# Sample attention: values product computed per head pair in four 32-row output tiles, with a narrower head selection on the vector engine

A Trainium2 kernel in raw Bass, reviewed for correctness before it was run.

## The reference

~~~python
import math
import numpy as np
import jax, jax.numpy as jnp
from jax import lax
D_MODEL = 1024
BATCH = 1
SEQ = 2048
DEPTH = 1
DEC_BATCH = 8
DEC_SEQ = 16
PAST_LEN = 1024
CHUNK = 64
Q_BLOCK = 128
FOX_DIM = 64
FOX_HEADS = (D_MODEL // 2) // FOX_DIM
FOX_WIDTH = FOX_HEADS * FOX_DIM
GDN_DK = 128
GDN_DV = 128
GDN_HEADS = (D_MODEL // 2) // GDN_DV
GDN_QK = GDN_HEADS * GDN_DK
GDN_WIDTH = GDN_HEADS * GDN_DV
GDN_CONV_CH = 2 * GDN_QK + GDN_WIDTH
GDN_CONV = 4
MIX_WIDTH = FOX_WIDTH + GDN_WIDTH
D_FF = ((8 * D_MODEL // 3 + 127) // 128) * 128
FFN_CONV = 3
N_IN = 3 * FOX_WIDTH + FOX_HEADS + GDN_CONV_CH + 2 * GDN_HEADS + GDN_WIDTH
EPS = 1e-6
kernel_name = 'hybrid_fox_gdn_convffn_stream_step'
def rmsnorm(x, w):
    xf = x.astype(jnp.float32)
    y = xf * lax.rsqrt(jnp.mean(xf * xf, axis=-1, keepdims=True) + EPS)
    return (y * w.astype(jnp.float32)).astype(x.dtype)
def l2norm(x):
    xf = x.astype(jnp.float32)
    return xf * lax.rsqrt(jnp.sum(xf * xf, axis=-1, keepdims=True) + EPS)
def causal_dwconv(x_hist, w):
    width = w.shape[0]
    T = x_hist.shape[1] - (width - 1)
    acc = x_hist[:, 0:T] * w[0]
    for i in range(1, width):
        acc = acc + x_hist[:, i:i + T] * w[i]
    return acc
def fox_block(qi, cq, qpos, k, v, ck):
    scale = FOX_DIM ** -0.5
    logits = jnp.einsum('bqhd,bkhd->bhqk', qi, k, preferred_element_type=jnp.float32) * scale
    logits = logits + cq[..., :, None] - ck[..., None, :]
    mask = jnp.arange(k.shape[1])[None, :] <= qpos[:, None]
    logits = jnp.where(mask, logits, -jnp.inf)
    p = jax.nn.softmax(logits, axis=-1).astype(v.dtype)
    return jnp.einsum('bhqk,bkhd->bqhd', p, v)
def fox_prompt(q, k, v, logf):
    B, S, H, D = q.shape
    nb = S // Q_BLOCK
    c = jnp.cumsum(logf, axis=1).transpose(0, 2, 1)
    qb = q.reshape(B, nb, Q_BLOCK, H, D).transpose(1, 0, 2, 3, 4)
    cqb = c.reshape(B, H, nb, Q_BLOCK).transpose(2, 0, 1, 3)
    posb = jnp.arange(S).reshape(nb, Q_BLOCK)
    o = lax.map(lambda a: fox_block(a[0], a[1], a[2], k, v, c), (qb, cqb, posb))
    return o.transpose(1, 0, 2, 3, 4).reshape(B, S, H * D)
def gdn_chunked(q, k, v, g, beta, s0, chunk):
    B, T, H, DK = q.shape
    DV = v.shape[-1]
    n = T // chunk
    def blocks(a):
        return a.reshape(B, n, chunk, H, a.shape[-1]).transpose(1, 0, 3, 2, 4)
    qc, kc, vc = blocks(q), blocks(k), blocks(v)
    gc = g.reshape(B, n, chunk, H).transpose(1, 0, 3, 2)
    bc = beta.reshape(B, n, chunk, H).transpose(1, 0, 3, 2)
    G = jnp.cumsum(gc, axis=-1)
    incl = jnp.tril(jnp.ones((chunk, chunk), dtype=bool))
    strict = jnp.tril(jnp.ones((chunk, chunk), dtype=bool), -1)
    decay = jnp.exp(jnp.where(incl, G[..., :, None] - G[..., None, :], -jnp.inf))
    kb = kc * bc[..., None]
    L = jnp.where(strict, jnp.einsum('nbhid,nbhjd->nbhij', kb, kc) * decay, 0.0)
    eye = jnp.eye(chunk, dtype=jnp.float32)
    rhs = jnp.concatenate([vc * bc[..., None], kb * jnp.exp(G)[..., None]], axis=-1)
    sol = lax.linalg.triangular_solve(eye + L, rhs, left_side=True, lower=True)
    u, w = sol[..., :DV], sol[..., DV:]
    a_qk = jnp.einsum('nbhid,nbhjd->nbhij', qc, kc) * decay
    def step(S, xs):
        qi, ki, Gi, ui, wi, ai = xs
        delta = ui - jnp.einsum('bhck,bhkv->bhcv', wi, S)
        o = (jnp.einsum('bhck,bhkv->bhcv', qi * jnp.exp(Gi)[..., None], S)
             + jnp.einsum('bhij,bhjv->bhiv', ai, delta))
        g_last = Gi[..., -1:]
        S = (S * jnp.exp(g_last)[..., None]
             + jnp.einsum('bhck,bhcv->bhkv', ki * jnp.exp(g_last - Gi)[..., None], delta))
        return S, o
    s_final, o = lax.scan(step, s0, (qc, kc, G, u, w, a_qk))
    o = o.transpose(1, 0, 3, 2, 4).reshape(B, T, H, DV)
    return o, s_final
def hybrid_layer(x, fox_past, gdn_conv_hist, gdn_state, ffn_conv_hist,
                 w_in, b_fox_f, gdn_conv_w, gdn_a_log, gdn_dt_bias, gdn_norm_w, w_o,
                 norm_mix_w, norm_ffn_w, w_up, ffn_conv_w, ffn_conv_b, w_down):
    f32 = jnp.float32
    B, T, _ = x.shape
    xn = rmsnorm(x, norm_mix_w)
    proj = jnp.einsum('btd,de->bte', xn, w_in)
    sizes = (FOX_WIDTH, FOX_WIDTH, FOX_WIDTH, FOX_HEADS, GDN_CONV_CH, GDN_HEADS, GDN_HEADS, GDN_WIDTH)
    idx = np.cumsum(sizes)[:-1].tolist()
    fq, fk, fv, ff, gqkv, ga, gb, gz = jnp.split(proj, idx, axis=-1)
    q = fq.reshape(B, T, FOX_HEADS, FOX_DIM)
    k = fk.reshape(B, T, FOX_HEADS, FOX_DIM)
    v = fv.reshape(B, T, FOX_HEADS, FOX_DIM)
    logf = jax.nn.log_sigmoid(ff.astype(f32) + b_fox_f.astype(f32))
    if fox_past is None:
        o_fox = fox_prompt(q, k, v, logf)
    else:
        k_past, v_past, logf_past = fox_past
        P = k_past.shape[1]
        k_all = jnp.concatenate([k_past.astype(k.dtype), k], axis=1)
        v_all = jnp.concatenate([v_past.astype(v.dtype), v], axis=1)
        c = jnp.cumsum(jnp.concatenate([logf_past.astype(f32), logf], axis=1), axis=1).transpose(0, 2, 1)
        o_fox = fox_block(q, c[:, :, P:], P + jnp.arange(T), k_all, v_all, c).reshape(B, T, FOX_WIDTH)
    hist = jnp.concatenate([gdn_conv_hist.astype(gqkv.dtype), gqkv], axis=1)
    new_gdn_conv = hist[:, T:]
    qkv = jax.nn.silu(causal_dwconv(hist, gdn_conv_w))
    gq, gk, gv = jnp.split(qkv, [GDN_QK, 2 * GDN_QK], axis=-1)
    qd = l2norm(gq.reshape(B, T, GDN_HEADS, GDN_DK)) * (GDN_DK ** -0.5)
    kd = l2norm(gk.reshape(B, T, GDN_HEADS, GDN_DK))
    vd = gv.reshape(B, T, GDN_HEADS, GDN_DV).astype(f32)
    g = -jnp.exp(gdn_a_log.astype(f32)) * jax.nn.softplus(ga.astype(f32) + gdn_dt_bias.astype(f32))
    beta = jax.nn.sigmoid(gb.astype(f32))
    o_gdn, new_gdn_state = gdn_chunked(qd, kd, vd, g, beta, gdn_state.astype(f32), min(CHUNK, T))
    z = jax.nn.silu(gz.astype(f32)).reshape(B, T, GDN_HEADS, GDN_DV)
    o_gdn = (rmsnorm(o_gdn, gdn_norm_w) * z).reshape(B, T, GDN_WIDTH)
    mix = jnp.concatenate([o_fox.astype(x.dtype), o_gdn.astype(x.dtype)], axis=-1)
    h = x + jnp.einsum('bte,ed->btd', mix, w_o)
    hn = rmsnorm(h, norm_ffn_w)
    up = jnp.einsum('btd,df->btf', hn, w_up)
    uhist = jnp.concatenate([ffn_conv_hist.astype(up.dtype), up], axis=1)
    new_ffn_conv = uhist[:, T:]
    uc = causal_dwconv(uhist, ffn_conv_w) + ffn_conv_b
    gate, val = jnp.split(uc, 2, axis=-1)
    h = h + jnp.einsum('btf,fd->btd', jax.nn.silu(gate) * val, w_down)
    return h, (k, v, logf, new_gdn_state, new_gdn_conv, new_ffn_conv)
def setup_inputs(seed: int = 0) -> dict:
    key = jax.random.key(seed)
    ks = jax.random.split(key, 24)
    f32 = jnp.float32
    def nrm(k, shape, s):
        return s * jax.random.normal(k, shape, f32)
    x_prompt = nrm(ks[0], (BATCH, SEQ, D_MODEL), 1.0)
    x_sample = nrm(ks[1], (DEC_BATCH, DEC_SEQ, D_MODEL), 1.0)
    cache_fox_k = nrm(ks[2], (DEPTH, DEC_BATCH, PAST_LEN, FOX_HEADS, FOX_DIM), 1.0)
    cache_fox_v = nrm(ks[3], (DEPTH, DEC_BATCH, PAST_LEN, FOX_HEADS, FOX_DIM), 1.0)
    cache_fox_logf = jax.nn.log_sigmoid(3.0 + nrm(ks[4], (DEPTH, DEC_BATCH, PAST_LEN, FOX_HEADS), 0.5))
    state_gdn = nrm(ks[5], (DEPTH, DEC_BATCH, GDN_HEADS, GDN_DK, GDN_DV), 0.3)
    state_gdn_conv = nrm(ks[6], (DEPTH, DEC_BATCH, GDN_CONV - 1, GDN_CONV_CH), 1.0)
    state_ffn_conv = nrm(ks[7], (DEPTH, DEC_BATCH, FFN_CONV - 1, 2 * D_FF), 1.0)
    w_in = nrm(ks[8], (DEPTH, D_MODEL, N_IN), D_MODEL ** -0.5)
    b_fox_f = 3.0 + nrm(ks[9], (DEPTH, FOX_HEADS), 0.5)
    gdn_conv_w = nrm(ks[10], (DEPTH, GDN_CONV, GDN_CONV_CH), GDN_CONV ** -0.5)
    gdn_a_log = jnp.log(jax.random.uniform(ks[11], (DEPTH, GDN_HEADS), f32, 1.0, 16.0))
    dt = jnp.exp(jax.random.uniform(ks[12], (DEPTH, GDN_HEADS), f32, math.log(1e-3), math.log(1e-1)))
    gdn_dt_bias = dt + jnp.log(-jnp.expm1(-dt))
    gdn_norm_w = 1.0 + nrm(ks[13], (DEPTH, GDN_DV), 0.02)
    w_o = nrm(ks[14], (DEPTH, MIX_WIDTH, D_MODEL), MIX_WIDTH ** -0.5)
    norm_mix_w = 1.0 + nrm(ks[15], (DEPTH, D_MODEL), 0.02)
    norm_ffn_w = 1.0 + nrm(ks[16], (DEPTH, D_MODEL), 0.02)
    w_up = nrm(ks[17], (DEPTH, D_MODEL, 2 * D_FF), D_MODEL ** -0.5)
    ffn_conv_w = nrm(ks[18], (DEPTH, FFN_CONV, 2 * D_FF), FFN_CONV ** -0.5)
    ffn_conv_b = nrm(ks[19], (DEPTH, 2 * D_FF), 0.01)
    w_down = nrm(ks[20], (DEPTH, D_FF, D_MODEL), D_FF ** -0.5)
    norm_final_w = 1.0 + nrm(ks[21], (D_MODEL,), 0.02)
    return {'x_prompt': x_prompt, 'x_sample': x_sample,
            'cache_fox_k': cache_fox_k, 'cache_fox_v': cache_fox_v, 'cache_fox_logf': cache_fox_logf,
            'state_gdn': state_gdn, 'state_gdn_conv': state_gdn_conv, 'state_ffn_conv': state_ffn_conv,
            'w_in': w_in, 'b_fox_f': b_fox_f, 'gdn_conv_w': gdn_conv_w, 'gdn_a_log': gdn_a_log,
            'gdn_dt_bias': gdn_dt_bias, 'gdn_norm_w': gdn_norm_w, 'w_o': w_o,
            'norm_mix_w': norm_mix_w, 'norm_ffn_w': norm_ffn_w, 'w_up': w_up,
            'ffn_conv_w': ffn_conv_w, 'ffn_conv_b': ffn_conv_b, 'w_down': w_down,
            'norm_final_w': norm_final_w}
def reference(x_prompt, x_sample, cache_fox_k, cache_fox_v, cache_fox_logf, state_gdn,
              state_gdn_conv, state_ffn_conv, w_in, b_fox_f, gdn_conv_w, gdn_a_log, gdn_dt_bias,
              gdn_norm_w, w_o, norm_mix_w, norm_ffn_w, w_up, ffn_conv_w, ffn_conv_b, w_down,
              norm_final_w):
    hp, hs = x_prompt, x_sample
    Bp = x_prompt.shape[0]
    sp_list, ss_list = [], []
    for l in range(DEPTH):
        lw = (w_in[l], b_fox_f[l], gdn_conv_w[l], gdn_a_log[l], gdn_dt_bias[l], gdn_norm_w[l], w_o[l],
              norm_mix_w[l], norm_ffn_w[l], w_up[l], ffn_conv_w[l], ffn_conv_b[l], w_down[l])
        hp, sp = hybrid_layer(
            hp, None,
            jnp.zeros((Bp, GDN_CONV - 1, GDN_CONV_CH), hp.dtype),
            jnp.zeros((Bp, GDN_HEADS, GDN_DK, GDN_DV), jnp.float32),
            jnp.zeros((Bp, FFN_CONV - 1, 2 * D_FF), hp.dtype), *lw)
        hs, ss = hybrid_layer(
            hs, (cache_fox_k[l], cache_fox_v[l], cache_fox_logf[l]),
            state_gdn_conv[l], state_gdn[l], state_ffn_conv[l], *lw)
        sp_list.append(sp)
        ss_list.append(ss)
    pk, pv, pf, ps, pc, pfc = [jnp.stack(a) for a in zip(*sp_list)]
    sk, sv, sf, sst, sc, sfc = [jnp.stack(a) for a in zip(*ss_list)]
    y_prompt = rmsnorm(hp, norm_final_w)
    y_sample = rmsnorm(hs, norm_final_w)
    return (y_prompt, y_sample, pk, pv, pf, ps, pc, pfc, sk, sv, sf, sst, sc, sfc)
_drawn_inputs = setup_inputs
def setup_inputs(seed=0):
    import zlib
    import numpy as np
    out = dict(_drawn_inputs(seed))
    spreads = {}
    factors = {'cache_fox_logf': 5.432,
     'gdn_norm_w': 6.299,
     'norm_ffn_w': 2.839,
     'ffn_conv_b': 8.0,
     'norm_final_w': 2.747}
    for name, (base, spread) in spreads.items():
        noise = np.random.default_rng([zlib.crc32(name.encode()), seed]).standard_normal(out[name].shape)
        drawn = base * np.exp(spread * noise) if base else spread * noise
        out[name] = __import__('jax').numpy.asarray(drawn.astype(out[name].dtype))
    for name, factor in factors.items():
        out[name] = (out[name] * factor).astype(out[name].dtype)
    return out
~~~

## The kernel before

This version passed the check below.

Parts that the change does not touch are left out, as marked.

~~~python
from contextlib import ExitStack
import concourse.bass as bass
from concourse import mybir
P = 128
NEG = -1e30
EPS = 1e-6
F32 = mybir.dt.float32
F32R = mybir.dt.float32r
ALU = mybir.AluOpType
ACT = mybir.ActivationFunctionType
AX = mybir.AxisListType
BANK = 512
class Phase:
    def __init__(self, nc, name):
        self.nc, self.name, self.sems, self.stack = nc, name, [], ExitStack()
    def sb(self, name, shape, dt=F32):
        return self.stack.enter_context(self.nc.sbuf_tensor(f"{self.name}_{name}", shape, dt))
    def sem(self, name):
        s = self.nc.alloc_semaphore(f"{self.name}_{name}")
        self.sems.append(s)
        return s
    def close(self):
# ... lines 23 to 25 left out
class Step:
    def __init__(self, eng, sem):
        self.eng, self.sem, self.n = eng, sem, 0
    def __call__(self, ins):
        self.n += 1
        ins.then_inc(self.sem, 1)
        self.eng.wait_ge(self.sem, self.n)
def spread(ap, shape):
    return ap.to_broadcast(list(shape))
def make_constants(nc, c, pool, step, later, upto):
    DB, DS = c["DB"], c["DS"]
# ... lines 37 to 84 left out
def project(nc, c, io, bank, ph):
    D, FW, FH, GC, GH, GW, CW = (c[k] for k in ("D", "FW", "FH", "GC", "GH", "GW", "CW"))
    DB, DS, SEQ, NT = c["DB"], c["DS"], c["SEQ"], c["NT"]
    KD, NCH, H3 = D // P, GC // P, CW - 1
    RS = DB * H3
    R = RS + H3
# ... lines 91 to 94 left out
    NS = FH + 2 * GH
    HB = KD // 2
    TOK = SEQ + P
# ... lines 98 to 103 left out
    NR = len(pieces)
    WW = max(b - a for a, b in pieces)
    NQ = FW // P
    weights = pieces + [(ch * P, (ch + 1) * P) for ch in range(NQ)] + [(off_g + ch * P, off_g + (ch + 1) * P) for ch in range(NCH)]
    NW = len(weights)
    CK = 436
    chunks = [(n * CK, CK, False) for n in range(4)] + [(4 * CK, TOK - 4 * CK, True)]
    NK = len(chunks)
    Q = NQ * NK
    assert Q % 2 == 0
    TP = SEQ - 4 * CK
    NB3 = 3
    NV = KD + CW * NCH
    RW = KD * WW
# ... lines 118 to 121 left out
    GAP = 2144
# ... lines 123 to 153 left out
    AHEAD = 6
    groups = [(0,)] + [(t, t + 1) for t in range(1, NT, 2)]
    group_of = {t: g for g, ts in enumerate(groups) for t in ts}
    LR = H3 + TP + DB * (H3 + DS)
# ... lines 158 to 178 left out
    HIST_TURNED = 2
# ... lines 180 to 212 left out
    def sync(sp, first_loads, first_tokens):
# ... lines 214 to 240 left out
        for p in range(NR):
            for t in range(NT):
# ... lines 243 to 246 left out
                skip = outs[p][2]
                sp.dma_start(rows_dst(p, t), rows[:, r % NB3, skip:skip + halves]).then_inc(rows_stored[r % NB3], 16)
                if t == (11 if p == 0 else 8):
                    load_w(p + 2)
# ... lines 251 to 358 left out
    def scalar(act):
# ... lines 360 to 380 left out
        def row_out(p, t):
# ... lines 382 to 388 left out
            func = ACT.Silu if outs[p][0] == "z" else ACT.Copy
            nc.scalar.activation(rows[:, r % NB3, 0:n], bank[:, 2 + r % 2, 0:n], func).then_inc(rows_out, 1)
        def channel_out(ch, n):
            i = ch * NK + n
# ... lines 393 to 504 left out
    def vector(dve, first_sums):
# ... lines 506 to 533 left out
        def gates():
            sh = [P, NT, NS]
            dve.wait_ge(gates_read, 2 * NT)
            nc.vector.tensor_tensor(gy[:], gy[:], spread(sign[:].unsqueeze(1), sh), ALU.mult).then_inc(gate_v, 1)
            dve.wait_ge(gate_v, 1)
            nc.vector.tensor_tensor(gy[:], gy[:], spread(shift[:].unsqueeze(1), sh), ALU.add).then_inc(gate_v, 1)
            dve.wait_ge(gate_v, 2)
            nc.vector.tensor_scalar(gpos[:], gy[:], 0.0, None, ALU.max).then_inc(gate_v, 1)
# ... lines 542 to 645 left out
class Delta:
    PERIOD = 72.0
    ROOTS = 1.6
    def __init__(self, ph, nc, c, io, bank, banks, r, early, prj):
        self.nc, self.c, self.io, self.bank, self.r, self.prj = nc, c, io, bank, r, prj
        GH, GC, DV, DB, SEQ = (c[k] for k in ("GH", "GC", "DV", "DB", "SEQ"))
# ... lines 652 to 712 left out
    def sync(self, sp):
        s, io, GH, NC = self.s, self.io, self.GH, self.NC
        DV, FW, DB = (self.c[k] for k in ("DV", "FW", "DB"))
# ... lines 716 to 748 left out
    def tensor(self, pe):
        s, c, GH = self.s, self.c, self.GH
        DB, DS = c["DB"], c["DS"]
# ... lines 752 to 768 left out
        def gate_sums(t):
# ... lines 770 to 777 left out
            mm.then_inc(s["gsum_mm"], 1)
        def pairs(t, r, lhsT, rhs, sem):
            for h in range(GH):
                mm = pe.matmul(self.at(t, r, h), lhsT[:, h, :], rhs[:, h, :], start=True, stop=True)
# ... lines 782 to 1012 left out
    def vector(self, dve):
# ... lines 1014 to 1018 left out
        for t in range(self.NC + 1):
# ... lines 1020 to 1029 left out
            dve.wait_ge(s["squares_ready"], 2 * t + 2)
            nc.vector.tensor_reduce(self.ss[:], self.sq[:], AX.X, ALU.add).then_inc(s["sumsq_ready"], 1)
            yield at + 6.0
            dve.wait_ge(s["tok_turned"], 3 * t + 3)
# ... lines 1034 to 1059 left out
            for n in range(1, self.levels(t)):
                l = self.level_at(t, n)
                yield l + 2.2
                dve.wait_ge(s["w_mm"], (self.LEVELS - 1) * t + n)
                tt(self.wn[:], self.heads(t, 1), spread(c["level"][n][:].unsqueeze(1), [P, GH, P]), V) \
                    .then_inc(s["w_ready"], 1)
                yield l + 4.8
# ... lines 1067 to 1075 left out
            if self.streams(t):
# ... lines 1077 to 1079 left out
                for b in range(2):
                    nc.vector.tensor_scalar(self.kd_b[:, b], self.kd[:], c["stream_rows"][:, b:b + 1], None, ALU.mult) \
                        .then_inc(s["kdb_ready"], 1)
            else:
# ... lines 1084 to 1089 left out
                dve.wait_ge(s["o_sq"], t + 1)
                nc.vector.tensor_reduce(self.so[:], self.osq[:], AX.X, ALU.add).then_inc(s["o_sum"], 1)
        t = self.NC
        end = self.last_at(t)
        for b in range(DB):
# ... lines 1095 to 1100 left out
            if b + 2 < DB:
                nc.vector.tensor_scalar(self.kd_b[:, b % 2], self.kd[:], c["stream_rows"][:, b + 2:b + 3], None,
                                        ALU.mult).then_inc(s["kdb_ready"], 1)
            if b == 1:
                dve.wait_ge(s["o_sq"], t + 1)
                nc.vector.tensor_reduce(self.so[:], self.osq[:], AX.X, ALU.add).then_inc(s["o_sum"], 1)
class Prompt:
    SPEED = 0.62
    LEAD = 9.5
    KC, KM = 66, 98
    def __init__(self, ph, nc, c, io, bank, banks, r, streams, early, prj):
        self.nc, self.c, self.io, self.bank, self.r, self.streams, self.prj = nc, c, io, bank, r, streams, prj
        self.rows, self.keys, self.out = banks[0:2], banks[2:4], banks[4]
        FH, FD, SEQ = (c[k] for k in ("FH", "FD", "SEQ"))
        NB = SEQ // P
# ... lines 1116 to 1120 left out
        self.v = ph.sb("p_v", [P, 2, NB, FD + 1])
        self.k_hi, self.k_lo, self.q_both, self.q_hi = (ph.sb("p_" + n, [rows, 2, SEQ], F32R) for n, rows in (
            ("k_hi", P), ("k_lo", self.KM), ("q_both", P), ("q_hi", self.KM)))
        self.cneg, self.c_left = ph.sb("p_cneg", [P, FH, NB]), ph.sb("p_c_left", [P, FH, NB])
# ... lines 1125 to 1127 left out
        self.top_parts = ph.sb("p_top_parts", [P, 2, 4, self.KM], F32R)
        self.pT = ph.sb("p_pT", [P, 3, BANK])
        self.oT, self.inv, self.o = ph.sb("p_oT", [FD + 1, BANK]), ph.sb("p_inv", [P, 2, 4]), ph.sb("p_o", [P, 2, 4, FD])
        self.s = {n: ph.sem("p_" + n) for n in (
# ... lines 1132 to 1179 left out
    def row_bank(self, r):
        return self.bank[:, self.rows[r % 2], :]
    def load_k(self, sp, h):
        cols = slice(h * self.FD, (h + 1) * self.FD)
        for e in range(2):
            sp.dma_start(self.ktok[:, :, e * self.FD:(e + 1) * self.FD], self.io["k_p"][:, cols].rearrange("(n p) d -> p n d", p=P)) \
# ... lines 1186 to 1256 left out
    def rows_tensor(self, pe):
# ... lines 1258 to 1277 left out
        def logits(r, G, i, j):
            h, g = divmod(G, self.NG)
            a, wide = h % 2, self.row_width(G, i, j)
            cols, keys = slice((4 * g + i) * P, (4 * g + i + 1) * P), slice(j * BANK, j * BANK + wide)
            out = self.row_bank(r)[:, 0:wide]
            if G in (0, self.NG) and i == 0:
# ... lines 1284 to 1320 left out
    def keys_tensor(self, pe):
        s = self.s
        for (G, b), at in self.key_at.items():
            h, g = divmod(G, self.NG)
            u, a, wide = self.first_key[G] + b, h % 2, self.width(G, b)
            keys, cols = slice(b * P, (b + 1) * P), slice((g + 1) * BANK - wide, (g + 1) * BANK)
            out = self.bank[:, self.keys[u % 2], BANK - wide:BANK]
            yield at
# ... lines 1329 to 1339 left out
    def values_tensor(self, pe):
        s = self.s
        for (G, b), at in self.key_at.items():
# ... lines 1343 to 1349 left out
            pe.matmul(self.bank[0:self.FD + 1, self.out, BANK - wide:BANK], self.v[:, h % 2, b, :],
                      self.pT[:, u % 3, BANK - wide:BANK], start=(b == 0), stop=(b == last)).then_inc(s["pv_mm"], 1)
    def rows_scalar(self, act):
        s, nc, FD = self.s, self.nc, self.FD
# ... lines 1354 to 1371 left out
    def q_scalar(self, act):
        s, nc, FD = self.s, self.nc, self.FD
        for (h, n), at in self.q_at.items():
            cols = slice(n * BANK, (n + 1) * BANK)
            yield at + 1.4
            if n == 0:
# ... lines 1378 to 1383 left out
    def q_vector(self, dve):
        s, nc, FD = self.s, self.nc, self.FD
        for (h, n), at in self.q_at.items():
            cols = slice(n * BANK, (n + 1) * BANK)
            rows = self.q_both[FD:P, h % 2, cols]
            yield at + 2.6
            dve.wait_ge(s["hi_ready"], 8 * h + 4 + n + 1)
            nc.vector.scalar_tensor_tensor(rows, self.q_raw[FD:P, cols], float(FD) ** -0.5, rows.bitcast(F32),
                                           ALU.mult, ALU.subtract).then_inc(s["q_ready"], 1)
    def keys_scalar(self, act):
        s, nc = self.s, self.nc
        for (G, b), at in self.key_at.items():
# ... lines 1396 to 1401 left out
            after(act, s["pv_mm"], u - 2)
            nc.scalar.activation(self.pT[:, u % 3, BANK - wide:BANK], self.bank[:, self.keys[u % 2], BANK - wide:BANK],
                                 ACT.Exp).then_inc(s["p_ready"], 1)
    def out_scalar(self, act):
# ... lines 1406 to 1420 left out
    def vector(self, dve):
        s, nc, NB, FD = self.s, self.nc, self.NB, self.FD
        tt = nc.vector.tensor_tensor
        def keep_lo(r, h, n):
            a, cols = h % 2, slice(n * BANK, (n + 1) * BANK)
            dve.wait_ge(s["hi_ready"], 8 * h + n + 1)
            tt(self.k_lo[0:FD, a, cols], self.row_bank(r)[0:FD], self.k_hi[0:FD, a, cols], ALU.subtract) \
                .then_inc(s["row_free"], 1)
        def row_max(r, G, i, j):
# ... lines 1430 to 1433 left out
            nc.vector.tensor_reduce(self.low[:, G % 2, i, j:j + 1], self.row_bank(r)[:, 0:self.row_width(G, i, j)],
                                    AX.X, ALU.max).then_inc(s["row_free"], 1)
            if i == 3 and j == g:
                dve.wait_ge(s["row_free"], r + 1)
                top, hi, lo = self.top[:, G % 2, :], self.top_parts[:, G % 2, :, 96], self.top_parts[:, G % 2, :, 97]
                nc.vector.tensor_reduce(top, self.low[:, G % 2, :, 0:g + 1], AX.X, ALU.max).then_inc(s["top_step"], 1)
                if G == 0:
                    dve.wait_ge(s["edges_ready"], 2)
# ... lines 1442 to 1449 left out
        def normalise(r, G):
# ... lines 1451 to 1455 left out
            if G >= 2:
                dve.wait_ge(s[f"o_stored{a}"], 16 * (G // 2))
            tt(self.o[:, a], turned[:, :, 0:FD], spread(self.inv[:, a, :].unsqueeze(2), [P, 4, FD]), ALU.mult) \
                .then_inc(s["row_free"], 1)
        for r, (at, tag) in enumerate(self.uses):
# ... lines 1461 to 1482 left out
            else:
                yield at + 1.6
                normalise(r, tag[1])
class Sample:
    PERIOD = 33.0
    def __init__(self, ph, nc, c, io, bank, banks, sums, tok, prj):
        self.nc, self.c, self.io, self.bank, self.sums, self.tok, self.prj = nc, c, io, bank, sums, tok, prj
        self.turned, self.logit, self.last = banks[0:2], banks[2:4], banks[4]
        FH, FD, FW, DB, DS, PAST = (c[k] for k in ("FH", "FD", "FW", "DB", "DS", "PAST"))
        self.NP, self.NK = FW // P, PAST // P
        NP, NK = self.NP, self.NK
        assert FW == NP * P and 2 * FD == P and NK == 8 and NP == 4 and FH * DS == P and 2 * DB * FH == P
        assert DS == 16 and PAST == 2 * BANK and self.logit[1] == self.logit[0] + 1
        self.k0 = ph.sb("s_k0", [P, NK, FW])
        self.head_of, self.stream_of = ph.sb("s_head_of", [P, FH]), ph.sb("s_stream_of", [P, DB])
        self.s = {n: ph.sem("s_" + n) for n in (
            "new_loaded new_turned new_ready k_loaded0 k_loaded1 f_loaded v_loaded0 v_loaded1 q_ready f_step suffix_mm "
            "suffix_ready rows_mm rows_out kt_mm kt_out_v kt_out_a s_mm s_out max_ready p_ready inv_ready pt_mm pt_out_v pt_out_a "
            "pv_mm o_out o_ready o_stored wo_loaded").split()}
    def place(self, sb, prompt, lent):
        c, NP, NK = self.c, self.NP, self.NK
        FH, FD, FW, DB, DS, PAST = (c[k] for k in ("FH", "FD", "FW", "DB", "DS", "PAST"))
        self.prompt, self.begin = prompt, prompt.end + 9.0
        self.k = (self.k0, sb("k1", [P, NK, FW]))
        self.v, self.v_new = sb("v", [P, 2, NK, FW]), sb("v_new", [DS, 2, FW])
        self.kT = self.tok[:].rearrange("p a n d -> p (a n d)").rearrange("p (c t) -> p c t", c=NP)
        self.q_tok, self.k_tok, self.f_new = sb("q_tok", [P, FW]), sb("k_tok", [P, FW]), sb("f_new", [P, 32 + FH])
        self.qT, self.kT_new, self.q_heads = sb("qT", [P, NP, P]), sb("kT_new", [P, NP, P]), sb("q_heads", [P, 2, NP, P])
        self.pick = sb("pick", [P, 2, P], F32R)
        self.new_l, self.new_r = sb("new_l", [32 + FH, P]), sb("new_r", [32 + FH, P])
        self.logits, self.low = sb("logits", [P, PAST + DS]), sb("low", [P, 3])
        self.neg_max, self.row_sum, self.inv_sum = sb("nmax", [P, 1]), sb("rsum", [P, 1]), sb("inv", [P, 2])
        self.pT, self.pT_new = sb("pT", [P, NK, P]), sb("pT_new", [DS, P])
        self.all_heads = self.q_tok[:].rearrange("p (h d) -> p h d", d=FD)
        self.o = self.k_tok[:].rearrange("p (b d) -> p b d", d=FD)
        flat = lent[:].rearrange("p b h n -> p (b h n)")
        self.f = flat[:, 0:BANK].rearrange("p (b n h) -> p b n h", b=DB, n=NK)
        self.f_twice, self.f_after = (flat[:, (a + 1) * NK * P:(a + 2) * NK * P].rearrange("p (n r) -> p n r", r=P)
                                      for a in range(2))
    def at(self, b):
        return self.begin + 12.0 + b * self.PERIOD
    def turned_bank(self, n):
        return self.bank[:, self.turned[n % 2], :]
    def sync(self, sp):
        s, io, DB, DS, SEQ, FD = self.s, self.io, self.c["DB"], self.c["DS"], self.c["SEQ"], self.c["FD"]
        ck = io["cache_fox_k"].rearrange("l b (n p) h d -> (l b) p n (h d)", p=P)
        cv = io["cache_fox_v"].rearrange("l b (n p) h d -> (l b) p n (h d)", p=P)
        def load_k(b):
            if b >= 2:
                sp.wait_ge(s["kt_mm"], self.NK * (b - 1))
            sp.dma_start(self.k[b % 2][:], ck[b]).then_inc(s[f"k_loaded{b % 2}"], 16)
        def load_v(b):
            if b >= 2:
                sp.wait_ge(s["pv_mm"], b - 1)
            sp.dma_start(self.v[:, b % 2], cv[b]).then_inc(s[f"v_loaded{b % 2}"], 16)
            sp.dma_start(self.v_new[:, b % 2], io["v_s"][b * DS:(b + 1) * DS, :]).then_inc(s[f"v_loaded{b % 2}"], 16)
        def load_wo(n):
            sp.wait_ge(s["kt_mm"], self.NK * (DB - 1 + n))
# ... lines 1541 to 1544 left out
        def store(b):
            sp.wait_ge(s["o_ready"], b + 1)
            rows = slice(SEQ + b * DS, SEQ + (b + 1) * DS)
            sp.dma_start(io["mix_tok"][rows, 0:self.c["FW"]].rearrange("q (h d) -> h q d", d=FD), self.o[:, b, :]) \
                .then_inc(s["o_stored"], 16)
        yield -18.0
# ... lines 1551 to 1565 left out
                load_k(b + 2)
                yield self.at(b + 1) + 25.0
                load_v(b + 2)
            if b >= 1:
                yield self.at(b) + 29.0
                store(b - 1)
            if b >= DB - 3 and b + 1 < DB:
                yield self.at(b) + 35.0
                load_wo(b - (DB - 3))
        yield self.at(DB) + 20.0
        store(DB - 1)
        sp.wait_ge(s["o_stored"], 16 * DB)
        sp.wait_ge(s["wo_loaded"], 32)
    def tensor(self, pe):
        s, c, NP, NK, DB, DS = self.s, self.c, self.NP, self.NK, self.c["DB"], self.c["DS"]
        ident = c["ident"][:]
        def suffix_sums():
            pe.wait_ge(s["f_loaded"], 16)
            pe.wait_ge(s["f_step"], NK + 2)
            for n in range(NK):
                out = self.bank[:, self.logit[n // 4], (n % 4) * P:(n % 4 + 1) * P]
                pe.matmul(out, self.f_twice[:, n, :], c["after"][:], start=True, stop=False)
                mm = pe.matmul(out, self.f_after[:, n, :], c["ones"][:], start=False, stop=True)
            mm.then_inc(s["suffix_mm"], 1)
        def turn_k(b, n):
            if n == 0:
                pe.wait_ge(s[f"k_loaded{b % 2}"], 16 * (b // 2) + 16)
                after(pe, s["s_out"], 3 * b)
            after(pe, s["kt_out_v" if n % 2 == 0 else "kt_out_a"], (NK // 2) * b + n // 2)
            for p in range(NP):
                mm = pe.transpose(self.turned_bank(n)[:, p * P:(p + 1) * P], self.k[b % 2][:, n, p * P:(p + 1) * P], ident)
            mm.then_inc(s["kt_mm"], 1)
        def logits_of(b, g, half):
            a, out, keys = b % 2, self.bank[:, self.logit[g], :], slice(g * BANK, (g + 1) * BANK)
            if half == 0:
                if g == 0:
                    pe.wait_ge(s["q_ready"], 3 * b + 3)
                after(pe, s["pt_out_v"], 2 * b) if g == 0 else after(pe, s["pt_out_a"], b)
                pe.wait_ge(s["kt_out_v"], (NK // 2) * b + 2 * g + 2)
                pe.wait_ge(s["kt_out_a"], (NK // 2) * b + 2 * g + 2)
                pe.matmul(out, self.pick[:, a, :], self.sums[:, keys], start=True, stop=False)
            for p in range(2 * half, 2 * half + 2):
                mm = pe.matmul(out, self.q_heads[:, a, p, :], self.kT[:, p, keys], start=False, stop=p == NP - 1)
            if half:
                mm.then_inc(s["s_mm"], 1)
        def logits_new(b):
            a, cols, out = b % 2, slice(b * DS, (b + 1) * DS), self.turned_bank(0)[:, 0:DS]
            for p in range(NP):
                pe.matmul(out, self.q_heads[:, a, p, :], self.kT_new[:, p, cols], start=(p == 0), stop=False)
            if b == 0:
                pe.wait_ge(s["new_ready"], 10)
            pe.matmul(out, self.new_l[:], self.new_r[:, cols], start=False, stop=True).then_inc(s["s_mm"], 1)
        def turn_p(b):
            pe.wait_ge(s["p_ready"], b + 1)
            after(pe, s["o_out"], b)
            pe.transpose(self.bank[0:DS, self.last, 0:P], self.logits[:, NK * P:], ident).then_inc(s["pt_mm"], 1)
            for n in range(NK):
                mm = pe.transpose(self.bank[:, self.logit[n // 4], (n % 4) * P:(n % 4 + 1) * P],
                                  self.logits[:, n * P:(n + 1) * P], ident)
                if n % 4 == 3:
                    mm.then_inc(s["pt_mm"], 1)
        def values(b, part):
            a, out = b % 2, self.bank[:, self.last, :]
            if part == 0:
                pe.wait_ge(s[f"v_loaded{a}"], 32 * (b // 2) + 32)
                pe.wait_ge(s["pt_out_v"], 2 * b + 2)
                pe.matmul(out, self.pT_new[:], self.v_new[:, a, :], start=True, stop=False)
            if part == 2:
                pe.wait_ge(s["pt_out_a"], b + 1)
            for n in range(2 * part, 2 * part + 2):
                mm = pe.matmul(out, self.pT[:, n, :], self.v[:, a, n, :], start=False, stop=n == NK - 1)
            if part == 3:
                mm.then_inc(s["pv_mm"], 1)
        yield 28.0
        pe.wait_ge(self.prj.tail_ready, 3)
        suffix_sums()
        for n in range(NK):
            yield self.begin + 0.4 + 0.7 * n
            if n == 0:
                pe.wait_ge(self.prompt.s["row_free"], len(self.prompt.uses))
            turn_k(0, n)
        yield self.begin + 6.6
        pe.wait_ge(s["new_loaded"], 48)
        for p in range(NP):
            mm = pe.transpose(self.bank[:, self.logit[1], p * P:(p + 1) * P], self.k_tok[:, p * P:(p + 1) * P], ident)
        mm.then_inc(s["new_turned"], 1)
        yield self.begin + 7.8
        pe.wait_ge(s["new_ready"], 5)
        pe.matmul(self.bank[0:32 + c["FH"], self.last, 0:P], self.f_new[:], c["tri_s"][:], start=True, stop=True) \
            .then_inc(s["rows_mm"], 1)
        for b in range(DB + 1):
            at = self.at(b)
            if b < DB:
                for n in range(4):
                    yield at + 3.0 * n
                    if b == 0 and n == 0:
                        pe.wait_ge(s["new_ready"], 8)
                    logits_of(b, n // 2, n % 2)
                yield at + 12.0
                logits_new(b)
            if b >= 1:
                for n in range(4):
                    yield at + 13.0 + 3.0 * n
                    values(b - 1, n)
            if b + 1 < DB:
                for n in range(4):
                    yield at + 25.0 + 0.7 * n
                    turn_k(b + 1, n)
            if b < DB:
                yield at + 28.0
                turn_p(b)
            if b + 1 < DB:
# ... lines 1678 to 1687 left out
    def scalar(self, act):
# ... lines 1689 to 1700 left out
        for b in range(DB):
# ... lines 1702 to 1711 left out
            after(act, s["pv_mm"], b)
            nc.scalar.copy(self.pT[:, 4:, :], self.bank[:, self.logit[1], :].rearrange("p (b k) -> p b k", k=P)) \
                .then_inc(s["pt_out_a"], 1)
            for n in (5, 7):
# ... lines 1716 to 1718 left out
    def vector(self, dve):
        s, c, nc, NP, NK, DB, DS, FH, FD = (self.s, self.c, self.nc, self.NP, self.NK, self.c["DB"], self.c["DS"],
                                            self.c["FH"], self.c["FD"])
        tt, cp = nc.vector.tensor_tensor, nc.vector.tensor_copy
        PAST, ident = NK * P, c["ident"]
        def parts(b):
            a = b % 2
            for e in range(2):
                rows = self.q_heads[e * FD:(e + 1) * FD, a]
                dst = bass.AP(tensor=rows.tensor, offset=rows.offset + e * DS,
                              ap=[list(rows.ap[0]), [P + 2 * DS, NP], [1, DS]])
                cp(dst, self.qT[e * FD:(e + 1) * FD, :, b * DS:(b + 1) * DS]).then_inc(s["q_ready"], 1)
            nc.vector.tensor_scalar(self.pick[:, a, :].rearrange("p (h q) -> p h q", q=DS),
                                    spread(self.head_of[:].unsqueeze(2), [P, FH, DS]), self.stream_of[:, b:b + 1], None,
                                    ALU.mult).then_inc(s["q_ready"], 1)
        def logits_out(b, n):
            bk, at, w = ((self.logit[0], 0, BANK), (self.logit[1], BANK, BANK), (self.turned[0], PAST, DS))[n]
            dve.wait_ge(s["s_mm"], 3 * b + n + 1)
            if n == 0 and b >= 1:
                dve.wait_ge(s["pt_mm"], 3 * b)
            nc.vector.tensor_scalar(self.logits[:, at:at + w], self.bank[:, bk, 0:w], -1.0, None, ALU.mult, ALU.min,
                                    accum_out=self.low[:, n:n + 1]).then_inc(s["s_out"], 1)
        def k_out(b, n):
            dve.wait_ge(s["kt_mm"], NK * b + n + 1)
            after(dve, s["s_mm"], 3 * b)
            self.turned_out(cp, b, n, "kt_out_v")
        def out(b):
            dve.wait_ge(s["pv_mm"], b + 1)
            nc.vector.scalar_tensor_tensor(self.all_heads, self.bank[:, self.last, :].rearrange("p (h d) -> p h d", d=FD),
                                           self.inv_sum[:, b % 2:b % 2 + 1],
                                           spread(c["stream_rows"][:].unsqueeze(2), [P, FH, FD]), ALU.mult, ALU.mult) \
                .then_inc(s["o_out"], 1)
            dve.wait_ge(s["o_out"], b + 1)
            nc.vector.tensor_reduce(self.o[:, b, :], self.all_heads.rearrange("p h d -> p d h"), AX.X, ALU.add) \
                .then_inc(s["o_ready"], 1)
        yield 19.0
        nc.vector.tensor_reduce(self.head_of[:], ident[:].rearrange("p (m h) -> p h m", h=FH), AX.X, ALU.add) \
            .then_inc(s["new_ready"], 1)
        nc.vector.tensor_reduce(self.stream_of[:], ident[:].rearrange("p (e b h) -> p b e h", e=2, b=DB), AX.XY, ALU.add) \
            .then_inc(s["new_ready"], 1)
        nc.vector.memset(self.f_after[:, NK - 1, :], 0.0).then_inc(s["f_step"], 1)
        dve.wait_ge(s["f_loaded"], 16)
        for e in range(2):
            rows = self.f_twice.rearrange("p n (e b h) -> p e b n h", e=2, b=DB)
            cp(rows[:, e], self.f).then_inc(s["f_step"], 1)
        yield 24.5
        for n in range(NK - 2, -1, -1):
            dve.wait_ge(s["f_step"], NK + 1 - n)
            tt(self.f_after[:, n, :], self.f_after[:, n + 1, :], self.f_twice[:, n + 1, :], ALU.add) \
                .then_inc(s["f_step"], 1)
        yield 32.0
        dve.wait_ge(s["suffix_ready"], 1)
        low = self.sums[DB * FH:]
        tt(low, self.bank[DB * FH:, self.logit[0]:self.logit[0] + 2, :].rearrange("p a n -> p (a n)"),
           low.bitcast(F32), ALU.subtract).then_inc(s["suffix_ready"], 1)
        yield self.begin + 0.3
        dve.wait_ge(self.prompt.s["row_free"], len(self.prompt.uses))
        nc.vector.memset(self.q_heads[:], 0.0).then_inc(s["new_ready"], 1)
        nc.vector.memset(self.f_new[:, 0:32], 0.0).then_inc(s["new_ready"], 1)
        nc.vector.memset(self.new_l[:], 0.0).then_inc(s["new_ready"], 1)
        dve.wait_ge(s["new_ready"], 5)
        cp(self.new_l[0:DS].rearrange("q (h r) -> q h r", r=DS),
           spread(ident[0:DS, 0:DS].unsqueeze(1), [DS, FH, DS])).then_inc(s["new_ready"], 1)
        for n in range(0, NK, 2):
            yield self.kt_due(0, n)
            k_out(0, n)
        yield self.begin + 7.6
        dve.wait_ge(s["new_loaded"], 48)
        nc.vector.tensor_scalar(self.qT[:], self.qT[:], float(FD) ** -0.5, None, ALU.mult).then_inc(s["new_ready"], 1)
        dve.wait_ge(s["new_turned"], 1)
        cp(self.kT_new[:], self.bank[:, self.logit[1], :].rearrange("p (c t) -> p c t", t=P)).then_inc(s["new_ready"], 1)
        dve.wait_ge(s["new_ready"], 8)
        parts(0)
        yield self.begin + 10.0
        cp(self.new_l[32:].rearrange("k (h r) -> k h r", r=DS),
           spread(ident[32:32 + FH, 32:32 + FH].unsqueeze(2), [FH, FH, DS])).then_inc(s["new_ready"], 1)
        dve.wait_ge(s["rows_mm"], 1)
        nc.vector.tensor_scalar(self.new_r[:], self.bank[0:32 + FH, self.last, 0:P], -1.0, None, ALU.mult) \
            .then_inc(s["rows_out"], 1)
        dve.wait_ge(s["rows_out"], 1)
        cp(self.new_r[0:DS].rearrange("k (b r) -> k b r", r=DS),
           spread(c["causal_s"][0:DS, :].unsqueeze(1), [DS, DB, DS])).then_inc(s["new_ready"], 1)
        for b in range(DB):
            at = self.at(b)
            for n, due in enumerate((6.6, 12.6, 13.0)):
                yield at + due
                logits_out(b, n)
            dve.wait_ge(s["s_out"], 3 * b + 3)
            nc.vector.tensor_reduce(self.neg_max[:], self.low[:], AX.X, ALU.min).then_inc(s["max_ready"], 1)
            if b + 1 < DB:
                yield at + 15.0
# ... lines 1810 to 1823 left out
            after(dve, s["pv_mm"], b)
            cp(self.pT_new[:], self.bank[0:DS, self.last, 0:P]).then_inc(s["pt_out_v"], 1)
            dve.wait_ge(s["pt_mm"], 3 * b + 2)
            cp(self.pT[:, 0:4, :], self.bank[:, self.logit[0], :].rearrange("p (b k) -> p b k", k=P)) \
                .then_inc(s["pt_out_v"], 1)
            for n in (4, 6):
# ... lines 1830 to 1840 left out
def project_and_heads(nc, c, io, bank):
# ... lines 1842 to 1847 left out
    GH, GC, FH, NB = c["GH"], c["GC"], c["FH"], c["SEQ"] // P
# ... lines 1849 to 1894 left out
def mix_up_and_down(nc, c, io, bank):
# ... lines 1896 to 1899 left out
    M = c["FW"] + c["GW"]
    KD, KM, HB = D // P, M // P, BANK // P
    ND = D // BANK
    TOK = SEQ + P
    assert KM == 2 * HB and KD == 2 * HB and ND == 2 and KM == KD
    LATE = NT - 2
    NF2, H2 = F2 // P, FC - 1
    NF, RS = NF2 // 2, DB * H2
    R = RS + H2
    CK = 436
    chunks = [(n * CK, CK, False) for n in range(4)] + [(4 * CK, TOK - 4 * CK, True)]
    TP = SEQ - 4 * CK
    MIXED = H2 + TP
    NK, UNITS = len(chunks), 2 * len(chunks)
    STEPS = 2 * (3 * (NK - 1) + 6)
    JB = 4
    NI = NF2 // JB
# ... lines 1917 to 1947 left out
    NB, LATE_TAILS = NF2 // 4, (NF // 4, NF2 // 4 - 1)
# ... lines 1949 to 1954 left out
    EARLY = len(early_tails)
    tail_runs = [(0, 5), (5, 8), (8, 9), (9, 10), (10, 11)]
    assert all(tail_order[b - 1] - tail_order[a] == b - 1 - a for a, b in tail_runs)
    TAIL_STORED = 32 * len(tail_runs)
# ... lines 1959 to 1962 left out
    CUT = 18
# ... lines 1964 to 1966 left out
    WIDE = 3 * P
# ... lines 1968 to 1984 left out
    BANKS_CREDIT = 8
    SETUP = 4
    def rows(t):
        return slice(t * P, (t + 1) * P)
    def raw_w(k):
        stage = c["wo_stage"][k // HB][:].rearrange("p n f -> p (n f)")
        return stage[:, k % HB * D:(k % HB + 1) * D]
    def turned(t):
        return (hn_hi[:, :, rows(t)], hn_lo[:, :, rows(t)]) if t else (hn_hi[:, :, rows(0)], hn_hi[:, :, rows(NT - 2)])
    def x_place(t):
        return own[:].rearrange("p (k c) -> p k c", c=P) if t >= LATE else hi_raw[:, :, rows(NT - 1)]
    def h(t):
        return lo_raw[:, :, rows(t)]
    def of_half(tile, n):
        return tile[:, n * HB:(n + 1) * HB, :]
# ... lines 2000 to 2018 left out
    def each_chunk(i, a):
        for n, ch in enumerate(chunks):
            K = a * NK + n
            yield n, ch, 2 * UNITS * i + (UNITS * a + 2 * n), K % 2, NK * i + K // 2
    def parts(slot, e, n):
        _, width, mixed = chunks[n]
        if not mixed:
            return [(False, raw[:, slot, e, 0:H2 + width], acc[:, slot, e, 0:width], slice(0, width), width)]
        streams = raw[:, slot, e, MIXED:MIXED + DB * (H2 + DS)].rearrange("p (b r) -> p b r", b=DB)
        return [(False, raw[:, slot, e, 0:MIXED], acc[:, slot, e, 0:TP], slice(0, TP), TP),
                (True, streams, acc[:, slot, e, TP:TP + P].rearrange("p (b r) -> p b r", b=DB), slice(TP, TP + P), DS)]
    def state_place(n, tiles=1):
        at = n * JB * RS if n < 8 else BANK // 2 + (n - 8) * JB * RS
# ... lines 2032 to 2041 left out
    def block_cols(b):
        return slice(blocks[b][0] * P, (blocks[b][-1] + 1) * P)
    def block_width(b):
        return len(blocks[b]) * P
    def half_of(t, n):
        return bank[:, 2 * (t % 4) + n, :]
    def pairs_of_steps(eng, first, last, body):
# ... lines 2049 to 2072 left out
    ALONE = 4
    G_EARLY = 16 + 16 * (NF - 2) * NK // 2
    with nc.Block() as block:
        @block.sync
        def _(sp):
            def load_m(t):
                if t >= 1:
                    sp.wait_ge(s["in_mm"], 2 * t)
                sp.dma_start(own[:], io["mix_tok"][rows(t), :]).then_inc(s["m_loaded"], 16)
            def load_x(t):
                if t >= 1:
                    sp.wait_ge(s["h_ready"], ND * t)
                if t == LATE:
                    sp.wait_ge(s["in_mm"], 2 * NT)
                src = io["x_s"] if t == NT - 1 else io["x_p"][rows(t), :]
                sp.dma_start(x_place(t), src.rearrange("t (k c) -> t k c", c=P)).then_inc(s["x_loaded"], 16)
            def store_h(t):
                sp.wait_ge(s["h_ready"], ND * t + ND)
                sp.dma_start(io["h_tok"][rows(t), :].rearrange("t (k c) -> t k c", c=P), h(t)).then_inc(s[f"h_stored{t % 2}"], 16)
            def load(f):
                if not isinstance(f, int) or f >= 1:
# ... lines 2094 to 2589 left out
        def _(pool):
# ... lines 2591 to 2610 left out
            def load_h(t):
                pool.dma_start(y(t % 4), io["h_tok"][rows(t), :]).then_inc(y_loaded[t % 4], 16)
            nc.gpsimd.memset(dhalf, -0.5).then_inc(z["half_ready"], 1)
            pool.wait_ge(z["half_ready"], 1)
# ... lines 2615 to 2638 left out
def build(nc, arg, out):
    _, SEQ, D = arg["x_prompt"].shape
    DB, DS, _ = arg["x_sample"].shape
    _, _, PAST, FH, FD = arg["cache_fox_k"].shape
    _, _, GH, DK, DV = arg["state_gdn"].shape
    CW, GC = arg["gdn_conv_w"].shape[1:]
    FC, F2 = arg["ffn_conv_w"].shape[1:]
    c = dict(SEQ=SEQ, D=D, DB=DB, DS=DS, PAST=PAST, FH=FH, FD=FD, FW=FH * FD, GH=GH, DK=DK, DV=DV, GW=GH * DV,
             CW=CW, GC=GC, FC=FC, F2=F2, NT=SEQ // P + 1)
    assert arg["x_prompt"].shape[0] == 1 and DB * DS == P and FH * DS == P and DK == P and DV == P
    TOK = SEQ + P
    scratch = {n: nc.dram_tensor(f"scratch_{n}", s, F32, kind="Internal").ap() for n, s in (
        ("qch", (FH * FD, TOK)), ("z_tok", (TOK, GH * DV)), ("gb_tok", (TOK, 2 * GH)), ("gch", (GC, TOK)),
        ("mix_tok", (TOK, FH * FD + GH * DV)), ("h_tok", (TOK, D)), ("g", (F2 // 2, TOK)))}
    scratch["c_rows"] = nc.dram_tensor("scratch_c_rows", (2, c["FH"], SEQ), F32, kind="Internal").ap()
# ... lines 2654 to 2665 left out
    with ExitStack() as whole:
        bank = whole.enter_context(nc.psum_tensor("bank", [P, 8, BANK], F32))
        c["eps"] = whole.enter_context(nc.sbuf_tensor("eps", [P, 1], F32))
        with ExitStack() as kept:
            c["ident"] = kept.enter_context(nc.sbuf_tensor("ident", [P, P], F32))
            with ExitStack() as constants:
                def sb(name, shape):
                    return constants.enter_context(nc.sbuf_tensor(name, shape, F32))
# ... lines 2674 to 2683 left out
PHASES = [project_and_heads]
_INS = ['x_prompt', 'x_sample', 'cache_fox_k', 'cache_fox_v', 'cache_fox_logf', 'state_gdn', 'state_gdn_conv',
        'state_ffn_conv', 'w_in', 'b_fox_f', 'gdn_conv_w', 'gdn_a_log', 'gdn_dt_bias', 'gdn_norm_w', 'w_o',
        'norm_mix_w', 'norm_ffn_w', 'w_up', 'ffn_conv_w', 'ffn_conv_b', 'w_down', 'norm_final_w']
def kernel(**inputs):
# ... lines 2689 to 2693 left out
    for name in _INS:
        a = _np.ascontiguousarray(inputs[name])
        arrays[f"in_{name}_dram"] = a
        arg[name] = nc.dram_tensor(f"in_{name}_dram", a.shape, mybir.dt.from_np(a.dtype), kind="ExternalInput").ap()
# ... lines 2698 to 2704 left out
    out = [nc.dram_tensor(f"out_{i}_dram", shape, F32, kind="ExternalOutput").ap() for i, shape in enumerate(outs)]
# ... lines 2706 to 2709 left out
~~~

## The change

For each decode stream, the values product used to multiply all 128 (head, query) rows by all 512 value columns and then keep one head in eight. The new version runs four matmuls per key tile. Each takes the 32 rows of one head pair against that pair's 128 value columns and lands in its own 32 PSUM partitions, so the result is [128, 128]. A new mask `half_of`, derived from `stream_rows`, picks the right head of each pair. The vector engine's scaling and reduction therefore read a quarter of the elements, and the `new_ready` counts move up by one for the extra setup instruction.

~~~diff
--- before.py
+++ after.py
@@ -1494,8 +1494,9 @@
         assert FW == NP * P and 2 * FD == P and NK == 8 and NP == 4 and FH * DS == P and 2 * DB * FH == P
         assert DS == 16 and PAST == 2 * BANK and self.logit[1] == self.logit[0] + 1
         self.k0 = ph.sb("s_k0", [P, NK, FW])
         self.head_of, self.stream_of = ph.sb("s_head_of", [P, FH]), ph.sb("s_stream_of", [P, DB])
+        self.half_of = ph.sb("s_half_of", [P, 2])
         self.s = {n: ph.sem("s_" + n) for n in (
             "new_loaded new_turned new_ready k_loaded0 k_loaded1 f_loaded v_loaded0 v_loaded1 q_ready f_step suffix_mm "
             "suffix_ready rows_mm rows_out kt_mm kt_out_v kt_out_a s_mm s_out max_ready p_ready inv_ready pt_mm pt_out_v pt_out_a "
             "pv_mm o_out o_ready o_stored wo_loaded").split()}
@@ -1512,9 +1513,9 @@
         self.new_l, self.new_r = sb("new_l", [32 + FH, P]), sb("new_r", [32 + FH, P])
         self.logits, self.low = sb("logits", [P, PAST + DS]), sb("low", [P, 3])
         self.neg_max, self.row_sum, self.inv_sum = sb("nmax", [P, 1]), sb("rsum", [P, 1]), sb("inv", [P, 2])
         self.pT, self.pT_new = sb("pT", [P, NK, P]), sb("pT_new", [DS, P])
-        self.all_heads = self.q_tok[:].rearrange("p (h d) -> p h d", d=FD)
+        self.both_heads = self.q_tok[:, 0:P].rearrange("p (e d) -> p e d", d=FD)
         self.o = self.k_tok[:].rearrange("p (b d) -> p b d", d=FD)
         flat = lent[:].rearrange("p b h n -> p (b h n)")
         self.f = flat[:, 0:BANK].rearrange("p (b n h) -> p b n h", b=DB, n=NK)
         self.f_twice, self.f_after = (flat[:, (a + 1) * NK * P:(a + 2) * NK * P].rearrange("p (n r) -> p n r", r=P)
@@ -1577,9 +1578,9 @@
         sp.wait_ge(s["o_stored"], 16 * DB)
         sp.wait_ge(s["wo_loaded"], 32)
     def tensor(self, pe):
         s, c, NP, NK, DB, DS = self.s, self.c, self.NP, self.NK, self.c["DB"], self.c["DS"]
-        ident = c["ident"][:]
+        ident, PAIR = c["ident"][:], 2 * DS
         def suffix_sums():
             pe.wait_ge(s["f_loaded"], 16)
             pe.wait_ge(s["f_step"], NK + 2)
             for n in range(NK):
@@ -1612,9 +1613,9 @@
             a, cols, out = b % 2, slice(b * DS, (b + 1) * DS), self.turned_bank(0)[:, 0:DS]
             for p in range(NP):
                 pe.matmul(out, self.q_heads[:, a, p, :], self.kT_new[:, p, cols], start=(p == 0), stop=False)
             if b == 0:
-                pe.wait_ge(s["new_ready"], 10)
+                pe.wait_ge(s["new_ready"], 11)
             pe.matmul(out, self.new_l[:], self.new_r[:, cols], start=False, stop=True).then_inc(s["s_mm"], 1)
         def turn_p(b):
             pe.wait_ge(s["p_ready"], b + 1)
             after(pe, s["o_out"], b)
@@ -1624,17 +1625,20 @@
                                   self.logits[:, n * P:(n + 1) * P], ident)
                 if n % 4 == 3:
                     mm.then_inc(s["pt_mm"], 1)
         def values(b, part):
-            a, out = b % 2, self.bank[:, self.last, :]
+            a, out = b % 2, self.bank[:, self.last, 0:P]
+            pairs = [(slice(p * PAIR, (p + 1) * PAIR), slice(p * P, (p + 1) * P)) for p in range(NP)]
             if part == 0:
                 pe.wait_ge(s[f"v_loaded{a}"], 32 * (b // 2) + 32)
                 pe.wait_ge(s["pt_out_v"], 2 * b + 2)
-                pe.matmul(out, self.pT_new[:], self.v_new[:, a, :], start=True, stop=False)
+                for rows, cols in pairs:
+                    pe.matmul(out[rows], self.pT_new[:, rows], self.v_new[:, a, cols], start=True, stop=False)
             if part == 2:
                 pe.wait_ge(s["pt_out_a"], b + 1)
             for n in range(2 * part, 2 * part + 2):
-                mm = pe.matmul(out, self.pT[:, n, :], self.v[:, a, n, :], start=False, stop=n == NK - 1)
+                for rows, cols in pairs:
+                    mm = pe.matmul(out[rows], self.pT[:, n, rows], self.v[:, a, n, cols], start=False, stop=n == NK - 1)
             if part == 3:
                 mm.then_inc(s["pv_mm"], 1)
         yield 28.0
         pe.wait_ge(self.prj.tail_ready, 3)
@@ -1649,18 +1653,18 @@
         for p in range(NP):
             mm = pe.transpose(self.bank[:, self.logit[1], p * P:(p + 1) * P], self.k_tok[:, p * P:(p + 1) * P], ident)
         mm.then_inc(s["new_turned"], 1)
         yield self.begin + 7.8
-        pe.wait_ge(s["new_ready"], 5)
+        pe.wait_ge(s["new_ready"], 6)
         pe.matmul(self.bank[0:32 + c["FH"], self.last, 0:P], self.f_new[:], c["tri_s"][:], start=True, stop=True) \
             .then_inc(s["rows_mm"], 1)
         for b in range(DB + 1):
             at = self.at(b)
             if b < DB:
                 for n in range(4):
                     yield at + 3.0 * n
                     if b == 0 and n == 0:
-                        pe.wait_ge(s["new_ready"], 8)
+                        pe.wait_ge(s["new_ready"], 9)
                     logits_of(b, n // 2, n % 2)
                 yield at + 12.0
                 logits_new(b)
             if b >= 1:
@@ -1743,19 +1747,21 @@
             after(dve, s["s_mm"], 3 * b)
             self.turned_out(cp, b, n, "kt_out_v")
         def out(b):
             dve.wait_ge(s["pv_mm"], b + 1)
-            nc.vector.scalar_tensor_tensor(self.all_heads, self.bank[:, self.last, :].rearrange("p (h d) -> p h d", d=FD),
+            nc.vector.scalar_tensor_tensor(self.both_heads, self.bank[:, self.last, 0:P].rearrange("p (e d) -> p e d", d=FD),
                                            self.inv_sum[:, b % 2:b % 2 + 1],
-                                           spread(c["stream_rows"][:].unsqueeze(2), [P, FH, FD]), ALU.mult, ALU.mult) \
+                                           spread(self.half_of[:].unsqueeze(2), [P, 2, FD]), ALU.mult, ALU.mult) \
                 .then_inc(s["o_out"], 1)
             dve.wait_ge(s["o_out"], b + 1)
-            nc.vector.tensor_reduce(self.o[:, b, :], self.all_heads.rearrange("p h d -> p d h"), AX.X, ALU.add) \
+            nc.vector.tensor_reduce(self.o[:, b, :], self.both_heads.rearrange("p e d -> p d e"), AX.X, ALU.add) \
                 .then_inc(s["o_ready"], 1)
         yield 19.0
         nc.vector.tensor_reduce(self.head_of[:], ident[:].rearrange("p (m h) -> p h m", h=FH), AX.X, ALU.add) \
             .then_inc(s["new_ready"], 1)
         nc.vector.tensor_reduce(self.stream_of[:], ident[:].rearrange("p (e b h) -> p b e h", e=2, b=DB), AX.XY, ALU.add) \
+            .then_inc(s["new_ready"], 1)
+        nc.vector.tensor_reduce(self.half_of[:], c["stream_rows"][:].rearrange("p (m e) -> p e m", e=2), AX.X, ALU.add) \
             .then_inc(s["new_ready"], 1)
         nc.vector.memset(self.f_after[:, NK - 1, :], 0.0).then_inc(s["f_step"], 1)
         dve.wait_ge(s["f_loaded"], 16)
         for e in range(2):
@@ -1775,9 +1781,9 @@
         dve.wait_ge(self.prompt.s["row_free"], len(self.prompt.uses))
         nc.vector.memset(self.q_heads[:], 0.0).then_inc(s["new_ready"], 1)
         nc.vector.memset(self.f_new[:, 0:32], 0.0).then_inc(s["new_ready"], 1)
         nc.vector.memset(self.new_l[:], 0.0).then_inc(s["new_ready"], 1)
-        dve.wait_ge(s["new_ready"], 5)
+        dve.wait_ge(s["new_ready"], 6)
         cp(self.new_l[0:DS].rearrange("q (h r) -> q h r", r=DS),
            spread(ident[0:DS, 0:DS].unsqueeze(1), [DS, FH, DS])).then_inc(s["new_ready"], 1)
         for n in range(0, NK, 2):
             yield self.kt_due(0, n)
@@ -1786,9 +1792,9 @@
         dve.wait_ge(s["new_loaded"], 48)
         nc.vector.tensor_scalar(self.qT[:], self.qT[:], float(FD) ** -0.5, None, ALU.mult).then_inc(s["new_ready"], 1)
         dve.wait_ge(s["new_turned"], 1)
         cp(self.kT_new[:], self.bank[:, self.logit[1], :].rearrange("p (c t) -> p c t", t=P)).then_inc(s["new_ready"], 1)
-        dve.wait_ge(s["new_ready"], 8)
+        dve.wait_ge(s["new_ready"], 9)
         parts(0)
         yield self.begin + 10.0
         cp(self.new_l[32:].rearrange("k (h r) -> k h r", r=DS),
            spread(ident[32:32 + FH, 32:32 + FH].unsqueeze(2), [FH, FH, DS])).then_inc(s["new_ready"], 1)
~~~

## The check

The check is the build for the chip, then a run in the instruction-level simulator with its race detector on. The run must end, and the outputs must be finite and agree with the reference within bounds. The ways it can end:

A. it passes
B. a data race: two accesses to the same memory (SBUF, PSUM or DRAM) that nothing orders, a PSUM bank conflict among them
C. a semaphore race: a wait that different increments can meet, or an increment or clear that is not ordered with a wait and can change what the wait sees
D. deadlock or hang: instructions wait on each other for ever, whether the build finds the cycle, the simulator stops, or the run times out
E. NaN or inf turns up in an output or on the way
F. wrong values: finite, but they differ from the reference by more than the check allows
G. a read of memory that was never written or still holds another tile's data, or an access out of bounds
H. the build refuses the kernel: no space, an operand or instruction that the hardware rules do not allow, or a check of the builder such as low-precision accumulation
I. the chip stops the program with an error

## The review, before the run

**Indices.** Row r of `logits` is h*16+q. With `PAIR = 32`, pair p owns rows 32p..32p+31, which are heads 2p and 2p+1. `cols` = p*128..p*128+127 are the value columns of those same heads. Bank column e*64+d is therefore head 2p+e.

`half_of` sums `stream_rows` over m in `"p (m e) -> p e m"`, so `half_of[r, e]` is 1 exactly when (r//16)%2 == e. The wrong head's product is finite and multiplied by zero. The reduce over `"p e d -> p d e"` leaves [P, 64], matching `self.o[:, b, :]`. Safe.

**PSUM accumulation.** Four groups are open at once in bank `last`, each beginning with `start=True`. Their outputs are partitions 0, 32, 64 and 96, each 32 wide. The Trainium skill's PSUM page says a starting matmul clears written-bits only for the bank times the quadrants it writes. One pair's start therefore cannot erase another's sum. All 128 partitions and columns 0:P are written before `out(b)` reads them. Safe.

**Column tiles.** M=32 with K=16 for `pT_new`, and K=128 for `pT`. The TensorE page allows output starts at 0/32/64/96, with the start as the column tile. The operands are plain F32 and every contraction starts at partition 0. The code passes no tile position, so the builder must infer it, including at partition 96. No visible line already does this, so a builder refusal is possible.

**Bank `last` reuse.**
- `turn_p(b)` transposes into `bank[0:DS, last, 0:P]` after `after(pe, s["o_out"], b)`, when `out(b-1)` has read the bank.
- `values(b, 0)` waits `pt_out_v >= 2*b + 2`, which covers the copy to `pT_new`, before the starts overwrite it.
- `out(b)` waits `pv_mm >= b+1`. The increment sits on the last pair's n=7 matmul, and matmuls complete in program order even across tiles. `turn_k` already relies on a single increment after four transposes.

**Operand reuse.** The copies into `pT_new` and `pT` wait `pv_mm >= b`, and `load_v(b)` waits `pv_mm >= b-1`. `pv_mm` still rises once per stream. The second half of `pT` is guarded by `pt_out_a` at part 2. Safe.

**`new_ready` counts.** The increments now run: `head_of` 1, `stream_of` 2, `half_of` 3, three memsets 4–6, first `new_l` copy 7, `qT` 8, `kT_new` 9, second `new_l` copy 10, `new_r` 11.
- The waits became 6 (dve, and pe before `f_new`), 9 (dve, and pe before `logits_of`) and 11 (pe before `new_l`/`new_r`). All match.
- The vector engine's wait for 9 also covers `half_of` before the first `out`.
- No other wait on it is visible.

**Scratch.** `both_heads` is the first 128 columns of `q_tok`, rewritten by `out(b)` in order on one engine, with `o_out` waited between the multiply and the reduce. Rewriting it for the next stream follows the previous reduce through `pt_out_v` and `pv_mm`, as before.

**Space.** `s_half_of` costs 8 bytes per partition. The phase is packed, but this is tiny.

**Least trusted place.** The new read of `c["stream_rows"]` comes right after `yield 19.0`. Its earlier visible vector readers are Delta's stream work and `out`, both later. `make_constants(nc, c, pool, step, later, upto)` appears to build some constants later than `ident`. If the vector engine is not yet ordered after that write at 19.0, the detector reports a race. By then it has passed the projection and probably Delta's first steps, which use other constants or wait on TensorE work that does. An ordering through those is likely but lies outside the visible lines.

**Numerics.** The same fp32 products are summed in the same key order. Nothing is lost.

Chances: A 64%, B 12%, C 1%, D 2%, E 1%, F 4%, G 2%, H 13%, I 1%.

Forecast: A

## The result

The version passed the check. It also gave the right result on a Trainium2 chip.

## Which parts matter

Each of these was run through the same check:

- the change without its part at lines 1636 to 1653 (from `mm = pe.matmul(out, self.pT[:, n, :], self.v[:, a, n, :], start=False,`) of the kernel before: was refused by the build ("AssertionError: matmul output free dimension mismatch: expected 512 (rhs free dimension), but got 128 /   line 1878, in _: weave(prj.last_tensor(pe), d.tensor(pe), p.rows_tensor(pe), p.keys_tensor(pe), p.values_tensor(pe), t.tensor(pe)) /   line 638, in weave: at = next(programs[n], None)")
- the change without its part at lines 1758 to 1790 (from `.then_inc(s["new_ready"], 1)`) of the kernel before: deadlocked ("DeadlockException: Deadlock detected! / simulate(): machine quiescent with 30 timeline(s) still parked — deadlock: /   core 0 I-11723: parked on DeviceAcquire { device: Engine { engine: PE, component: WAIT_STAGE }, role: OTHER, parts: DeviceParts { mask: 65535, mode: 0 } }")

## Why

Two things carry the change: four accumulations open at once in one PSUM bank, and a setup count that grew by one.

**Shapes.** `out` became `self.bank[:, self.last, 0:P]`, sliced as `out[rows]` with 32 partitions, against `self.v[:, a, n, cols]` with 128 columns. A run decides that this narrowing had to be complete. With the old full-width line put back in the loop (and the first PE wait back at 5), the build stopped at "expected 512 (rhs free dimension), but got 128". The full version built, so the builder accepts these 32-partition outputs that start at partitions 0, 32, 64 and 96.

**Accumulation.** For each stream, four `start=True` matmuls open four groups in bank `last`. The Trainium skill's PSUM page says that a starting matmul clears the written-bits only over the bank and the 32-partition quadrants it writes. `PAIR = 2 * DS` is 32, so each group owns exactly one quadrant and no start erases another group's sum.

Two slips would lose this. Splitting by single heads of 16 rows would put two groups in one quadrant, which that page says are not independent, and half of the outputs would start off the 32-partition column tiles. Giving `start=True` only to the first pair would leave quadrants 1 to 3 without a start, adding onto earlier values wherever the written-bits are still set. Neither was run.

**Head selection.** Row h*16+q of pair p keeps column block e = h%2. `half_of[r, e]` sums `stream_rows` over the four m values, giving 1 where (r//16)%2 equals e. The reduce over e then leaves the right head. Output agreement supports this.

**Counts.** `new_ready` rises on the vector engine in this order:
- `head_of` 1, `stream_of` 2, `half_of` 3
- the three memsets 4 to 6, first `new_l` copy 7
- `qT` 8, `kT_new` 9
- second `new_l` copy 10, `new_r` copy 11

The waits are 6, 9 and 11. Leaving out lines 1758 to 1790 removed the `half_of` reduce and put the two vector waits back at 5 and 8. Only ten visible increments then remain, all before the vector engine's stream loop.

On the tensor engine the waits for 6 and 9 can still be met. `logits_new(0)`, which comes after them, waits for 11 and never gets it. The vector engine later stops in `logits_out(0, 2)` for `s_mm` 3, which only that same `logits_new(0)` raises. The run did deadlock with PE parked in its wait stage. The message does not name the semaphore; the count does.

The opposite slip, the new reduce with old waits, was not run. A vector wait left at 5 would not cover the `new_l` memset, which is increment 6. A tensor wait left at 10 would not cover the `new_r` copy.

**Bank reuse.** `after(pe, s["o_out"], b)` keeps `turn_p(b)` behind the previous `out`'s read of the bank. `pt_out_v >= 2*b + 2` keeps the new starts behind the `pT_new` copy. `pv_mm` still rises once per stream, on the last matmul in order.

**Not settled.** What orders the new read of `stream_rows` after its write lies in lines left out. The clean run under the race detector shows that an ordering exists in this build, but not which line gives it. No run isolates the mask or the start flags.

## On a chip

A simulator pass by itself leaves open whether silicon clears written-bits per quadrant when four column tiles share a bank, and whether 32-row tiles really complete in order behind the single `pv_mm` increment. The version also gave the right result on a Trainium2 chip, which supports the first for this kernel and is consistent with the second. This rests on that stated result and the code; how many chip runs were made is not shown.

## The review in hindsight

The forecast was right. Two steps decided it: matching the 32-row pairs to PSUM quadrants, and listing the eleven `new_ready` increments against the waits 6, 9 and 11. The deadlock with the `half_of` part left out agrees with that list.

The two doubts given most weight both turned out closed: a builder refusal of outputs at partition 96, and the order of the `stream_rows` read. The second could not be settled from the visible lines, and the review said so.

One argument was weak. For the single `pv_mm` increment behind four column tiles, it cited `turn_k`, which "already relies on a single increment after four transposes". Those transposes each fill the full partition range, so they show nothing about different column tiles. The statement just before it, that matmuls complete in program order across tiles, is what carries the point.

## What to carry to other kernels

When one wide matmul is split by output partitions into several accumulation groups open at once in one PSUM bank, check that each group owns whole 32-partition quadrants and has its own start. Check also that every matmul of the group is narrowed together. When an instruction is added to a chain that counts on one semaphore, renumber every increment in order and compare each wait on every engine. Here, taking out the increment while tensor waits kept the new counts ended in a deadlock.
